# A change to a kernel

A Trainium2 kernel in raw Bass for eight cores. Each change is traced through the code before it is run; then its result is given, and at the end why.

## The inputs

From the reference program:

~~~python
D_MODEL = 1024
BATCH = 1
SEQ = 512
DEPTH = 1
CHUNK = 64
MIX_W = D_MODEL
GLA_HEADS = 4
GLA_DV = MIX_W // 2 // GLA_HEADS
GLA_DK = GLA_DV // 2
GLA_QK_W = GLA_HEADS * GLA_DK
GLA_V_W = GLA_HEADS * GLA_DV
GLA_RANK = 16
GLA_GATE_NORM = 16.0
ATT_HEADS = 8
ATT_DH = (MIX_W - GLA_V_W) // ATT_HEADS
ATT_W = ATT_HEADS * ATT_DH
BAND_CHUNKS = 8
BAND = (BAND_CHUNKS + 1) * CHUNK
REL_CLIP = 128
PEER_HEADS = 8
N_KEYS = 128
N_EXPERTS = N_KEYS * N_KEYS
PEER_DK = 256
PEER_TOPK = 16
PEER_BLOCK = 128
PLE_DIM = 256
RMS_EPS = 1e-6
SPLIT_SIZES = (GLA_QK_W, GLA_QK_W, GLA_V_W, GLA_RANK, GLA_V_W, ATT_W, ATT_W, ATT_W)
SPLIT_POINTS = tuple(int(v) for v in np.cumsum(SPLIT_SIZES)[:-1])
IN_W = sum(SPLIT_SIZES)
kernel_name = 'hybrid_gla_bandattn_peer_ple'
_drawn_inputs = setup_inputs
def setup_inputs(seed: int = 0) -> dict:
    key = jax.random.key(seed)
    ks = jax.random.split(key, 20)
    nrm = jax.random.normal
    D = D_MODEL
    return {
        'x': nrm(ks[0], (BATCH, SEQ, D), jnp.float32),
        'p': nrm(ks[1], (DEPTH, BATCH, SEQ, PLE_DIM), jnp.float32),
        'norm_mix': 1.0 + 0.02 * nrm(ks[2], (DEPTH, D), jnp.float32),
        'w_in': nrm(ks[3], (DEPTH, D, IN_W), jnp.float32) * D ** -0.5,
        'gla_gate_w2': nrm(ks[4], (DEPTH, GLA_RANK, GLA_QK_W), jnp.float32) * GLA_RANK ** -0.5,
        'gla_gate_b': 0.1 * nrm(ks[5], (DEPTH, GLA_QK_W), jnp.float32),
        'gla_head_norm': 1.0 + 0.02 * nrm(ks[6], (DEPTH, GLA_DV), jnp.float32),
        'rel_bias': 0.1 * nrm(ks[7], (DEPTH, ATT_HEADS, 2 * REL_CLIP + 1), jnp.float32),
        'w_out': nrm(ks[8], (DEPTH, MIX_W, D), jnp.float32) * MIX_W ** -0.5,
        'norm_ffn': 1.0 + 0.02 * nrm(ks[9], (DEPTH, D), jnp.float32),
        'peer_wq': nrm(ks[10], (DEPTH, D, PEER_HEADS * PEER_DK), jnp.float32) * D ** -0.5,
        'peer_subkeys': nrm(ks[11], (DEPTH, PEER_HEADS, 2, N_KEYS, PEER_DK // 2), jnp.float32) * (PEER_DK // 2) ** -0.5,
        'peer_u': nrm(ks[12], (DEPTH, N_EXPERTS, D), jnp.float32) * D ** -0.5,
        'peer_v': nrm(ks[13], (DEPTH, N_EXPERTS, D), jnp.float32) * PEER_HEADS ** -0.5,
        'norm_ple': 1.0 + 0.02 * nrm(ks[14], (DEPTH, D), jnp.float32),
        'w_ple_gate': nrm(ks[15], (DEPTH, D, D), jnp.float32) * D ** -0.5,
        'w_ple': nrm(ks[16], (DEPTH, PLE_DIM, D), jnp.float32) * PLE_DIM ** -0.5,
        'final_norm': 1.0 + 0.02 * nrm(ks[17], (D,), jnp.float32),
    }
def setup_inputs(seed=0):
    import zlib
    import numpy as np
    out = dict(_drawn_inputs(seed))
    spreads = {}
    factors = {'gla_head_norm': 3.385,
     'rel_bias': 4.03,
     'norm_ple': 193.778,
     'final_norm': 23.755,
     'norm_ffn': 3.591}
    for name, (base, spread) in spreads.items():
        noise = np.random.default_rng([zlib.crc32(name.encode()), seed]).standard_normal(out[name].shape)
        drawn = base * np.exp(spread * noise) if base else spread * noise
        out[name] = __import__('jax').numpy.asarray(drawn.astype(out[name].dtype))
    for name, factor in factors.items():
        out[name] = (out[name] * factor).astype(out[name].dtype)
    return out
~~~

## The kernel

This version passes the check below. Parts that the changes do not touch are left out, as marked.

~~~python
import numpy as np
import concourse.bass as bass
from concourse import mybir
F32 = mybir.dt.float32
F32R = mybir.dt.float32r
I32 = mybir.dt.int32
U32 = mybir.dt.uint32
ALU = mybir.AluOpType
ACT = mybir.ActivationFunctionType
AX = mybir.AxisListType
P = 128
CORES = 8
SEQ, D = 512, 1024
NT, ND = SEQ // P, D // P
CHUNK = 64
OWN = SEQ - CHUNK
GLA_HEADS, GLA_DK, GLA_DV, RANK = 4, 64, 128, 16
QK_W, V_W = GLA_HEADS * GLA_DK, GLA_HEADS * GLA_DV
NP = GLA_HEADS // 2
ATT_HEADS, ATT_DH = 8, 64
# ... lines 21 to 29 left out
PH, NKEYS, TOPK, DK = 8, 128, 16, 128
N_EXPERTS = NKEYS * NKEYS
ROUNDS = PH // 2
PAIRS = ROUNDS * TOPK
PLE = 256
KE = PLE // P
# ... lines 36 to 38 left out
UC = 256
U_GK, U_GQ, U_AK, U_AQ, U_GV, U_OG, U_AV = 0, 1, (2, 4), (3, 5), 6, 8, 10
U_OUT, U_WQ, U_GATE = 12, 16, 24
N_UNITS = 28
RAW, SPLIT = 4, 3
LAST = N_UNITS - 1
BY_POOL = (3, 7, 9)
LENT, BY_SEQ = 14, range(U_WQ, U_WQ + 2)
BY_PARTS = U_WQ
WHOLE = range(U_WQ + 2, U_GATE)
MADE = (*range(15), 16, 15, 17, *range(U_GATE, N_UNITS))
# ... lines 50 to 56 stand in the diff
class Banks:
    def __init__(self, nc, banks):
        self.banks = banks
        self.full = [nc.alloc_semaphore(f"bank_full{b}") for b in range(len(banks))]
        self.free = [nc.alloc_semaphore(f"bank_free{b}") for b in range(len(banks))]
        self.jobs, self.uses, self.next = {}, [0] * len(banks), 0
# ... lines 63 to 68 stand in the diff
    def all_read(self, b):
        return self.free[b], self.uses[b]
    def at(self, name):
        return self.banks[self.jobs[name][0]]
    def is_free(self, name):
        b, n = self.jobs[name]
        return self.free[b], n
    def is_full(self, name):
        b, n = self.jobs[name]
        return self.full[b], n + 1
    def was_read(self, name):
        b, n = self.jobs[name]
        return self.free[b], n + 1
    def made(self, name):
        return self.full[self.jobs[name][0]], 1
    def read(self, name):
        return self.free[self.jobs[name][0]], 1
class Chain:
    def __init__(self, eng, sem):
        self.eng, self.sem, self.n = eng, sem, 0
# ... lines 89 to 91 left out
    def wait(self, n=None):
        self.eng.wait_ge(self.sem, self.n if n is None else n)
def build(nc, ins, out):
    sem = nc.alloc_semaphore
# ... lines 96 to 98 left out
    cursor = [base]
    def room(kib):
        at = cursor[0]
# ... lines 102 to 104 left out
    def at(name, shape, offset, dt=F32):
        return nc.alloc_sbuf_tensor_at(name, shape, dt, offset=offset)
    def own(name, shape, dt=F32):
        n = 4
        for s in shape[1:]:
            n *= s
        return at(name, shape, room((n + 31) // 32 * 32 / 1024), dt)
    KB = 1024
    a = room(48)
    XH, XL = at("xg_t_high", [P, ND, SEQ], a, F32R), at("xg_t_low", [P, ND, SEQ], a + 16 * KB, F32R)
    XT, VG, VA = at("x_t", [P, ND, SEQ], a + 32 * KB), \
# ... lines 116 to 122 stand in the diff
    KG, XF = at("gla_k_t", [P, NP, SEQ], b + 8 * KB), at("xf", [P, D], b + 8 * KB)
    OT = at("out_t", [P, ND, CHUNK], b + 8 * KB)
# ... lines 125 to 127 left out
    HF, HG = at("h_final_t", [P, ND, CHUNK], b + 16 * KB), at("h_final_gained_t", [P, ND, CHUNK], b + 18 * KB)
    c = room(16)
    BIAS, keys_t = at("bias", [P, HP, SEQ], c), at("keys_t", [P, 2 * PH, NKEYS], c)
    S = at("att_scores", [P, HP, SEQ], c + 8 * KB)
    mask = at("valid", [P, SEQ], c + 8 * KB)
    GLR = at("glr_t", [P, SEQ], c + 10 * KB)
# ... lines 134 to 143 stand in the diff
    wl = [own(f"w_low{j}", [P, ND, UC], F32R) for j in range(SPLIT)]
    wh.append(at("w_high_lent", [P, ND, UC], b + 8 * KB, F32R))
# ... lines 146 to 152 left out
    ident, dup, ones = own("ident", [P, P]), own("dup", [P, P]), own("ones", [P, SEQ])
    causal = own("causal", [P, CHUNK], I32)
    eps = own("eps", [P, 1])
    raw_last, gain_t = own("w_raw_last", [P, ND, UC]), own("gains_t", [P, 4 * ND])
    x2_at = cursor[0]
    X2 = own("own_split", [P, ND, 2 * CHUNK], F32R)
# ... lines 159 to 164 left out
    MT = own("mixed_t", [P, ND, CHUNK])
    parted_at = cursor[0]
# ... lines 167 to 174 stand in the diff
    QH = at("att_q_high", [P, HP, P], rm_at, F32R)
    RM, w2 = own("gla_rms", [P, QK_W]), own("gate_w2", [P, QK_W])
    assert cursor[0] >= mixed_end
    HT = own("h_gained_t", [P, ND, CHUNK])
# ... lines 179 to 181 left out
    R2 = [own("halves01", [P, 2 * UC]), at("halves23", [P, 2 * UC], silu_at)]
    R = [R2[j // 2][:, j % 2 * UC:(j % 2 + 1) * UC] for j in range(4)]
# ... lines 184 to 186 left out
    w_emb = [at("w_ple0", [P, D], b + 16 * KB), own("w_ple1", [P, D])]
    p_t = own("p_t", [P, KE, CHUNK])
# ... lines 189 to 194 stand in the diff
    best, nbest = own("best", [P, ROUNDS, TOPK]), own("neg_best", [P, ROUNDS])
    pos, posf, exf = own("pos", [P, TOPK], U32), own("pos_f", [P, TOPK]), own("expert_f", [P, TOPK])
    expert, last_parts = own("expert", [P, PAIRS], U32), own("last_expert_parts", [P, 2 * PARTED], U32)
    gate, gsum, ginv = own("gate", [P, PAIRS]), own("gate_sum", [P, ROUNDS]), own("gate_inv", [P, ROUNDS])
    acts, gel = own("acts", [P, PAIRS]), own("gelu", [P, PAIRS])
    bank = [nc.alloc_psum_tensor(f"bank{j}", [P, SEQ], F32) for j in range(8)]
    acc = bank[PSUM_RING:]
    ps = Banks(nc, bank)
    early = ["gk0", "gk1", "glr", "gq", "ak0", "rb", "ak1", "z0", "z1", "aq0", "gq_t", "ak2", "ak3", "aq1", ("gv", 0, 0),
             "aq0_t", "aq1_t"] + [("gv", 0, t) for t in range(1, NT)] + ["gla_s0", "gla_s1"] + \
        [("score", h) for h in range(HP)] + [("gv", 1, t) for t in range(NT)] + ["og0", "og1", "gla_o", ("av", 0, 0), "og_t"] + \
# ... lines 206 to 229 stand in the diff
    s_at0, s_mx, s_p, s_ri, s_pn = sem("gla_scores_cleared"), sem("att_max"), sem("att_exp"), sem("att_rinv_made"), \
        sem("att_normalised")
    s_sq, s_mt, s_mh, s_m2 = sem("gla_squared"), sem("gla_out_steps"), sem("mixed_high"), sem("mixed_split_made")
    s_sg, s_x2h, s_x2l = sem("out_gate_scaled"), sem("own_high"), sem("own_low")
    s_best, s_gexp, s_gate, s_idx, s_sel = sem("best_found"), sem("gate_exp_made"), sem("gate_steps"), \
        sem("experts_found"), sem("select_steps")
# ... lines 236 to 242 stand in the diff
    def low_done(n):
        mine = [k for k in MADE[:MADE.index(n) + 1] if (k in BY_POOL) == (n in BY_POOL)]
# ... lines 245 to 266 left out
    unit_last = ["gk1", "gq", "ak1", "aq0", "ak3", "aq1", ("gv", 0, NT - 1), ("gv", 1, NT - 1), "og0", "og1",
                 ("av", 0, NT - 1), ("av", 1, NT - 1)] + [f"wo{k}" for k in range(4)] + \
# ... lines 269 to 275 stand in the diff
        return k - o if o <= k < o + 6 else k % 2
    def was_folded(k):
# ... lines 278 to 280 left out
    with nc.Block() as block:
        @block.sync
        def _(sp):
            def unit(n):
                if n == BY_VALUES[0]:
                    sp.wait_ge(*ps.is_full("gla_o"))
                elif n in BY_KEYS:
                    sp.wait_ge(*ps.is_full("pv"))
                elif n == BY_MIXED[0]:
                    sp.wait_ge(*ps.is_full("wo3"))
# ... lines 291 to 297 stand in the diff
                    sp.wait_ge(*ps.was_read("og_t"))
                elif n >= RAW and n != LAST and n not in BY_SPARE:
                    sp.wait_ge(*low_done(before(n, raw_slot)))
                for d, to in raw_parts(n):
                    sp.dma_start(to.rearrange("p k n -> p (k n)"), ins["weights"][n, :, d.start * UC:d.stop * UC])\
                        .then_inc(s_raw[raw_slot(n)], 16)
# ... lines 304 to 335 left out
            for k in range(KE):
                sp.dma_start(w_emb[k][:], ins["w_ple"][:, k * D:(k + 1) * D]).then_inc(s_emb, 16)
            for n in range(U_AV, U_OUT):
                unit(n)
            for h in range(HP):
                sp.wait_ge(*ps.was_read(("score", h)))
# ... lines 342 to 349 stand in the diff
                sp.wait_ge(s_out, half + 1)
                sp.dma_start(out[:, half * SEQ // 2:(half + 1) * SEQ // 2], OT[:, mine, :].rearrange("p d t -> p (d t)"))\
                    .then_inc(s_stored, 16)
            sp.wait_ge(s_stored, 32)
        @block.gpsimd
        def _(pool):
# ... lines 356 to 372 left out
            def low(n):
                pool.wait_ge(*high_done(n))
# ... lines 375 to 385 stand in the diff
                nc.gpsimd.tensor_scalar(BIAS[:, h, 0:FAR], mask[:, 0:FAR], bias_far[:, h:h + 1], None, ALU.add)\
                    .then_inc(s_biased, 1)
                nc.gpsimd.tensor_tensor(BIAS[:, h, FAR:SEQ], BIAS[:, h, FAR:SEQ], mask[:, FAR:SEQ], ALU.add)\
# ... lines 389 to 406 stand in the diff
                    pool.wait_ge(s_val, j - RING + 1)
                if j < PAIRS - PARTED:
                    nc.gpsimd.indirect_dma_start(row[j % RING][:], None, ins["uv"], bass.IndirectOffsetOnAxis(
                        ap=expert[:, j:j + 1], axis=0)).then_inc(s_row[j % RING], 16)
# ... lines 411 to 424 left out
        def _(pe):
# ... lines 426 to 444 left out
            def halves(name, n, split, first=0, end=ND):
                if first == 0:
                    pe.wait_ge(*low_done(n))
                    pe.wait_ge(*ps.is_free(name))
                o, s = ps.at(name)[:, 0:UC], slot(n)
                for d in range(first, end):
                    mm(o, split[:, d, :], wh[s][:, d, :], start=(d == 0), stop=False)
                    last = mm(o, split[:, d, :], wl[s][:, d, :], start=False, stop=(d == ND - 1))
                if end == ND:
                    last.then_inc(*ps.made(name))
            def fold_t(name, k, part0=0, free=True):
                pe.wait_ge(*ps.was_read(parts[k]))
                if free:
                    pe.wait_ge(*ps.is_free(name))
                for i in range(2):
                    last = mm(ps.at(name)[:, (part0 + i) * CHUNK:(part0 + i + 1) * CHUNK], R[buffer(k)][:, i * P:(i + 1) * P],
                              dup[:, 0:CHUNK], start=True, stop=True)
                return last
# ... lines 463 to 560 left out
                    last = nc.tensor.transpose(ps.at(("p_t", h))[:, tok[t]], S[:, h, tok[t]], ident[:])
# ... lines 562 to 565 left out
            for h in range(HP):
                if h % 2 == 0:
                    for t in range(NT):
                        pe.wait_ge(*ps.was_read(("av", h // 2, t)))
                pe.wait_ge(*ps.was_read(("p_t", h)))
                for t in range(NT):
                    last = mm(ps.at("pv")[:, h * P:(h + 1) * P], VA[:, t, h * P:(h + 1) * P], PT[:, h, tok[t]],
# ... lines 573 to 583 stand in the diff
            halves("wo1", U_OUT + 1, M2, GLA_HEADS)
            add_t(0)
            halves("wo2", U_OUT + 2, M2, GLA_HEADS // 2)
            add_t(1)
# ... lines 588 to 593 stand in the diff
            halves(("wq", 0, 1), U_WQ + 1, X2, 0, ND // 2)
            pe.wait_ge(s_x2l, 3)
            for half in range(2):
                halves(("wq", 0, half), U_WQ + half, X2, ND // 2, ND - 2)
            pe.wait_ge(s_x2l, 4)
# ... lines 599 to 621 left out
            def query(r, half, side):
# ... lines 623 to 629 left out
                if side == 1:
# ... lines 631 to 661 stand in the diff
            for side in range(2):
                query(1, 1, side)
            for r in range(ROUNDS):
                for i in range(TOPK):
# ... lines 666 to 687 stand in the diff
                pe.wait_ge(s_hs, k + 1)
                for d in (2 * k, 2 * k + 1):
                    last = mm(ps.at("final")[:, 0:CHUNK], ones[:, 0:P], HS[:, d, :], start=(d == 0), stop=(d == ND - 1))
                if k == 3:
                    last.then_inc(*ps.made("final"))
            def fold_gate(k):
                fold_t(f"g{k}_t", 11 + k).then_inc(*ps.made(f"g{k}_t"))
            pe.wait_ge(s_x2l, 5)
# ... lines 696 to 701 stand in the diff
            fold_gate(0)
# ... lines 703 to 711 left out
        def _(act):
            A = nc.scalar.activation
# ... lines 714 to 736 left out
            def halves(name, **factor):
                k = parts.index(name)
                act.wait_ge(*ps.is_full(name))
                if before(k, buffer) is not None:
                    act.wait_ge(*was_folded(before(k, buffer)))
                A(R[buffer(k)][:], ps.at(name)[:, 0:UC], ACT.Copy, **factor).then_inc(*ps.read(name))
# ... lines 743 to 790 left out
            def value_rows(v, half, t):
                name, to = (v, half, t), VG if v == "gv" else VA
                act.wait_ge(*ps.is_full(name))
# ... lines 794 to 800 stand in the diff
            for i in range(2):
                act.wait_ge(*ps.was_read(f"aq{i}_t"))
            A(QH[:], QBD[:], ACT.Copy).then_inc(s_kqh, 1)
# ... lines 804 to 831 left out
            act.wait_ge(*ps.is_full("pv"))
            for par in range(2):
                mine = slice(par * ATT_DH, (par + 1) * ATT_DH)
                A(M2[mine, GLA_HEADS:ND, 0:CHUNK],
# ... lines 836 to 845 stand in the diff
                act.wait_ge(*ps.was_read(f"wo{k}_t"))
                A(X2[:, 2 * k:2 * k + 2, 0:CHUNK], HT[:, 2 * k:2 * k + 2, :], ACT.Copy).then_inc(s_x2h, 1)
            def query_t(r, half):
                act.wait_ge(*ps.is_full(("q_t", r, half)))
                if r:
                    act.wait_ge(*ps.is_full(("sc", r - 1)))
                A(QT[:, 2 * half:2 * half + 2, :], ps.at(("q_t", r, half))[:, 0:P].rearrange("p (s t) -> p s t", s=2),
                  ACT.Copy).then_inc(*ps.read(("q_t", r, half)))
# ... lines 854 to 861 left out
            for half in range(2):
                halves(("wq", 0, half))
# ... lines 864 to 873 stand in the diff
                  accum_out=gsum[:, r:r + 1]).then_inc(s_gexp, 1)
            gate_exp(0)
            act.wait_ge(*ps.is_full("value"))
            A(value[:].rearrange("p d t -> p (d t)"), ps.at("value")[:], ACT.Copy).then_inc(*ps.read("value"))
            for r in range(ROUNDS):
                for i in range(TOPK):
# ... lines 880 to 888 left out
                    for n, where in ((U_GATE, (1, 14)), (U_GATE + 1, (3, 0)), (U_GATE + 2, (3, 3)), (LAST, (3, 6))):
                        for half in range(2):
# ... lines 891 to 919 stand in the diff
        @block.vector
        def _(dve):
# ... lines 922 to 937 left out
            def invert(k):
                dve.wait_ge(s_rms, k + 1)
                V_.reciprocal(rstd[:, k:k + 1], rms[:, k:k + 1]).then_inc(s_rstd, 1)
                dve.wait_ge(s_rstd, k + 1)
# ... lines 942 to 989 left out
            V_.scalar_tensor_tensor(out=QG[:], in0=ps.at("gq_t")[:, 0:P].rearrange("p (m t) -> p m t", m=NP),
                                    scalar=GLA_DK ** -0.5, in1=RB[:, OWN:SEQ].unsqueeze(1).broadcast_to([P, NP, CHUNK]),
                                    op0=ALU.mult, op1=ALU.mult).then_inc(*ps.read("gq_t"))
# ... lines 993 to 1103 left out
            for par in range(2):
                mine = slice(par * ATT_DH, (par + 1) * ATT_DH)
                dve.wait_ge(s_mh, 2 + par)
                last = V_.tensor_tensor(M2[mine, GLA_HEADS:ND, CHUNK:2 * CHUNK],
                                        ps.at("pv")[mine, :].rearrange("p (h t) -> p h t", h=HP)
                                        [:, :, par * CHUNK:(par + 1) * CHUNK],
                                        M2[mine, GLA_HEADS:ND, 0:CHUNK].bitcast(F32), ALU.subtract)
# ... lines 1111 to 1128 stand in the diff
                if k == 1:
                    low(BY_SEQ[1])
# ... lines 1131 to 1199 left out
            def gates(r):
                dve.wait_ge(s_gexp, r + 1)
                V_.reciprocal(ginv[:, r:r + 1], gsum[:, r:r + 1]).then_inc(s_gate, 1)
                dve.wait_ge(s_gate, 2 * r + 1)
                g = gate[:, r * TOPK:(r + 1) * TOPK]
                V_.tensor_scalar(g, g, ginv[:, r:r + 1], None, ALU.mult).then_inc(s_gate, 1)
                dve.wait_ge(s_gate, 2 * r + 2)
# ... lines 1207 to 1213 stand in the diff
                V_.scalar_tensor_tensor(out=u, in0=u, scalar=1.0, in1=XF[:], op0=ALU.mult, op1=ALU.mult,
                                        accum_out=acts[:, j:j + 1]).then_inc(s_dot, 1)
# ... lines 1216 to 1222 stand in the diff
            found(0, 1, 2)
            found(0, 2, FOUND)
# ... lines 1225 to 1233 stand in the diff
            for r in range(ROUNDS):
                for i in range(TOPK):
# ... lines 1236 to 1253 left out
                            gates(r + 1)
                    for n, where in ((U_GATE, (2, 2)), (U_GATE + 1, (3, 2)), (U_GATE + 2, (3, 5)), (LAST, (3, 8))):
# ... lines 1256 to 1278 stand in the diff
            dve.wait_ge(s_hg, ND)
            for half in range(2):
                mine = slice(half * ND // 2, (half + 1) * ND // 2)
                V_.tensor_tensor(OT[:, mine, :], HG[:, mine, :], final[:].unsqueeze(1).broadcast_to([P, ND // 2, CHUNK]),
                                 ALU.mult).then_inc(s_out, 1)
_SHAPES = {
# ... lines 1285 to 1291 stand in the diff
    import concourse.bacc as bacc
    from concourse.bass_utils import run_bass_kernel_spmd
    nc = bacc.Bacc("TRN2", target_bir_lowering=False, num_devices=CORES, dynamic_dma_scratch_size=4096)
    ins = {n: nc.dram_tensor(n, s, F32, kind="ExternalInput").ap() for n, s in _SHAPES.items()}
# ... lines 1296 to 1303 left out
    wq = np.asarray(peer_wq)[0].reshape(D, 2, ROUNDS, UC).transpose(0, 2, 1, 3).reshape(D, PH * UC)
# ... lines 1305 to 1311 left out
    shared = {
# ... lines 1313 to 1316 left out
        "head_norm": np.asarray(gla_head_norm)[0].reshape(P, 1),
        "bias_near": by_pair(table[:, where]),
# ... lines 1319 to 1324 stand in the diff
        "w_ple": np.ascontiguousarray(rows(np.asarray(w_ple)[0])).reshape(P, KE * D),
    }
    seq, emb = np.asarray(x)[0], np.asarray(p)[0, 0]
    in_maps = []
    for core in range(CORES):
        seen = (core + 1) * CHUNK
        pad = SEQ - seen
        own = emb[core * CHUNK:seen].T
        valid = np.zeros((1, SEQ), np.float32)
        valid[:, :pad] = NEG
        mine = np.concatenate([np.zeros((pad, D), seq.dtype), seq[:seen]])
# ... lines 1336 to 1345 left out
~~~

## The check

Each version is built for the chip and then run in the instruction-level simulator with its race detector on. The run must end, and the outputs must be finite and agree with the reference within bounds. A version can fail by a data race, a semaphore race, a deadlock, NaN or inf, wrong values, a read of memory that it has not written, or a refusal by the build. The simulator fills memory that was never written with NaN and refuses most reads of bytes that still belong to an earlier tile. The race detector takes semaphore waits and drains, with what follows from them, as order. Queue order serves between TensorE's matmuls and transposes, except in the row-tile case below; on another engine it does not order a compute instruction's write after an earlier compute instruction's read, whatever the distance. It also counts as data races, when nothing orders them, two engines on one PSUM bank and 32-partition quadrant, reads included; two matmuls from different row tiles of one tiling mode into one bank and quadrant; and two Pool instructions in which different Q7 cores both read or both write the same 16 partitions, the cores being counted from each operand's start partition. A wait on an engine's compute instruction covers its earlier compute instructions. Most reads of SBUF or PSUM bytes last written under another tensor's name are refused, padding included.

## Change 1, to the kernel above

~~~diff
--- before.py
+++ after.py
@@ -50,7 +50,7 @@
 BY_VALUES, BY_SPARE, BY_MIXED, BY_KEYS = range(U_WQ + 2, U_WQ + 3), range(U_WQ + 3, U_WQ + 4), range(U_GATE, U_GATE + 2), range(U_GATE + 2, U_GATE + 3)
 G_MIX, G_FFN, G_PLE, G_FINAL = 0, ND, 2 * ND, 3 * ND
 FOUND = TOPK // 2
-RING, DIAGS, H_ROW, VALUE_ROW = 6, 4, 3, 4
+RING, DIAGS, GAIN_ROW, VALUE_ROW = 6, 4, 5, 4
 PARTED = 2
 PSUM_RING = 6
 WARM = 4
@@ -63,6 +63,9 @@
     def plan(self, names, ring):
         for name in names:
             b = self.next % ring
+            if name is None:
+                self.next = b + 1
+                continue
             self.jobs[name] = (b, self.uses[b])
             self.uses[b] += 1
             self.next = b + 1
@@ -116,7 +119,7 @@
         at("gla_values", [P, NT, V_W], a + 32 * KB), at("att_values", [P, NT, ATT_W], a + 40 * KB)
     KH = at("att_k_high", [P, HP, SEQ], a + 40 * KB, F32R)
     row = [at(f"expert_row{j}", [P, 2 * D], a + 8 * KB * j) for j in range(RING)]
-    H0, H = at("h_mixed", [P, D], a + 8 * KB * H_ROW), at("h", [P, D], a + 8 * KB)
+    GR, XROW = at("gain_rows", [P, D], a + 8 * KB * GAIN_ROW), at("x_own_rows", [P, D], a + 8 * KB * GAIN_ROW + 4 * KB)
     b = room(20)
     XR = [at(f"x_rows{t}", [P, D], b + (0, 4, 12, 16)[t] * KB) for t in range(NT)]
     KT, KL, PT = at("att_k_t", [P, HP, SEQ], b), at("att_k_low", [P, HP, SEQ], b, F32R), at("att_p_t", [P, HP, SEQ], b)
@@ -134,10 +137,10 @@
     w_rank, WR = at("w_rank", [P, ND, RANK], c + 12 * KB), at("w_rank_split", [P, ND, P // RANK, RANK], c, F32R)
     causal_f = at("causal_f", [P, CHUNK], c + 14 * KB)
     QT, rest = at("peer_q_t", [P, 4, CHUNK], c + 8 * KB), at("rest", [P, 2, NKEYS], c + 9 * KB)
-    diag = [at(f"diag{j}", [P, P], c + 10 * KB + j * KB // 2) for j in range(DIAGS)]
-    Z = [at(f"ple_gate{j}", [P, 2, CHUNK], c + (8 + j) * KB) for j in range(2)]
+    diag = [at(f"diag{j}", [P, CHUNK], c + 10 * KB + j * KB // 4) for j in range(DIAGS)]
+    Z = [at(f"ple_gate{j}", [P, 2, CHUNK], c + 8 * KB + j * KB // 2) for j in range(4)]
     value = at("ple_value_t", [P, ND, CHUNK], c + 12 * KB)
-    XI, HS = at("x_own_t", [P, ND, CHUNK], c + 14 * KB), at("h_final_squares_t", [P, ND, CHUNK], c + 14 * KB)
+    HS = at("h_squares_t", [P, ND, CHUNK], c + 14 * KB)
     raw_at = cursor[0]
     raw = [own(f"w_raw{j}", [P, ND, UC]) for j in range(RAW)]
     wh = [own(f"w_high{j}", [P, ND, UC], F32R) for j in range(SPLIT)]
@@ -167,8 +170,7 @@
     RB = own("rstd_rows", [P, SEQ])
     QC = own("own_sums", [P, NP, 2, CHUNK])
     QG, Q2 = own("gla_q", [P, NP, CHUNK]), own("gla_q_scaled", [P, NP, 2, CHUNK])
-    XO = own("x_own_gained_t", [P, ND, CHUNK])
-    XI_IN = at("x_own_t_in", [P, ND, CHUNK], cursor[0])
+    XI = own("x_own_t", [P, ND, CHUNK])
     QL = at("att_q_low", [P, HP, P], cursor[0], F32R)
     QBD = own("att_q_blocks", [P, HP, P])
     rm_at = cursor[0]
@@ -189,6 +191,7 @@
     nmax, rsum, rinv = own("att_nmax", [P, HP]), own("att_rsum", [P, HP]), own("att_rinv", [P, HP])
     ssq, rms, rstd = own("ssq", [P, NT + 2]), own("rms", [P, NT + 2]), own("rstd", [P, NT + 2])
     iota = own("iota", [P, NCAND])
+    ssq_half, sum_t, gate_rstd = own("own_ssq", [P, 2]), own("h_ssq_t", [P, CHUNK]), own("gate_rstd", [P, CHUNK])
     final, table_probe = own("final_rstd", [P, CHUNK]), own("table_probe", [P, 1])
     top, idx = own("top", [P, 2, TOPK]), own("top_idx", [P, 2, TOPK], U32)
     cv, cr, ce = own("cand_values", [P, NCAND]), own("cand_rest", [P, NCAND]), own("cand_experts", [P, NCAND])
@@ -206,24 +209,26 @@
         [("av", 0, 1), "gla_ssq", ("av", 0, 2), ("av", 0, 3)] + [("p_t", h) for h in range(HP)] + \
         [("av", 1, t) for t in range(NT)] + ["pv"]
     ps.plan(early, len(bank))
-    late = ["wo0", "wo1", "wo0_t", "wo2", "wo1_t", "wo3", "wo2_t", ("wq", 0, 0), ("wq", 0, 1), "wo3_t",
-            ("q_t", 0, 0), ("q_t", 0, 1), ("sc", 0), "gain0", "gain1", "value"]
+    late = ["wo0", "wo1", "wo0_t", "wo2", "wo1_t", "wo3", "wo2_t", "h0", ("wq", 0, 0), ("wq", 0, 1), "wo3_t",
+            ("q_t", 0, 0), ("q_t", 0, 1), None, ("sc", 0), "h1", "value"]
     for r in range(1, ROUNDS):
         late += [("q_t", r, 0), ("q_t", r, 1), ("sc", r)]
-    ps.plan(late + ["g0", "g1", "g2", "g3", "g0_t", "g1_t", "g2_t", "g3_t", "final"], PSUM_RING)
+    ps.plan(late + ["g0", "ssq", "g1", "g2", "g3", "g0_t", "g1_t", "g2_t", "g3_t", "final"], PSUM_RING)
     s_xt, s_x, s_gain, s_rank, s_small = [sem(f"x_t_loaded{d}") for d in range(ND)], \
         [sem(f"x_loaded{t}") for t in range(NT)], sem("gains_t_loaded"), sem("rank_loaded"), sem("small_loaded")
     s_raw0, s_hi0, s_lo0 = [sem(f"first_raw_loaded{i}") for i in range(3)], sem("first_high"), sem("first_low")
     s_bias, s_xi, s_keys, s_emb, s_pt_in = sem("bias_loaded"), sem("x_own_loaded"), sem("keys_loaded"), \
         sem("w_ple_loaded"), sem("p_loaded")
-    s_h0, s_h0_used = sem("h_mixed_copied"), sem("h_mixed_used")
-    s_xi_moved, s_hmade = sem("x_own_moved"), sem("h_made")
+    s_rows = sem("own_rows_loaded")
+    s_kept, s_hmade = sem("h_kept"), sem("h_made")
+    s_sq_t, s_sum_t, s_gate_rstd, s_z = sem("h_squared"), sem("h_ssq_made"), sem("gate_rstd_made"), sem("ple_gate_scaled")
+    s_zv = sem("ple_gate_valued")
     s_raw = [sem(f"raw_loaded{j}") for j in range(len(raw))]
     s_hi, s_gate_hi, s_lo_pool, s_lo_dve = sem("weights_high"), sem("gate_weights_high"), sem("weights_low_pool"), sem("weights_low_dve")
     s_const, s_dconst, s_biased, s_iota = sem("pool_consts"), sem("dve_consts"), sem("bias_masked"), sem("iota_made")
     s_ssq, s_rms, s_rstd, s_rd = sem("ssq_made"), sem("rms_made"), sem("rstd_made"), sem("rstd_diag_made")
-    s_xh, s_xl, s_wr, s_own, s_xo = sem("xg_t_high_made"), sem("xg_t_low_made"), sem("rank_weights_split"), \
-        sem("own_split_made"), sem("x_own_gained")
+    s_xh, s_xl, s_wr, s_own = sem("xg_t_high_made"), sem("xg_t_low_made"), sem("rank_weights_split"), \
+        sem("own_split_made")
     s_kqh, s_kql = sem("att_k_q_high"), sem("att_k_q_low")
     s_gz, s_w2 = sem("glr_split_made"), sem("gate_w2_split")
     s_chain_a, s_chain_d, s_kq = sem("gate_chain_act"), sem("gate_chain_dve"), sem("gla_k_q_scaled")
@@ -236,7 +241,6 @@
     s_row = [sem(f"expert_row_in{j}") for j in range(RING)]
     s_last_u, s_last_idx = [sem(f"last_expert_u_in{k}") for k in range(PARTED)], sem("last_expert_parts_found")
     s_dot, s_gelu, s_diag, s_val = sem("acts_made"), sem("gelu_made"), sem("diag_made"), sem("rows_added")
-    s_acc_a, s_acc_d, s_ht = sem("experts_added_act"), sem("experts_added_dve"), sem("h_transposed")
     s_gm, s_hf, s_hs, s_hg = sem("ple_gated"), sem("h_final"), sem("h_final_squared"), \
         sem("h_final_gained")
     s_table, s_final, s_out, s_stored = sem("tables_in"), sem("final_rstd_made"), sem("out_made"), sem("out_stored")
@@ -269,7 +273,7 @@
         [("wq", 0, half) for half in range(2)] + [("q_t", r, half) for r in range(1, ROUNDS) for half in range(2)] + \
         [f"g{k}" for k in range(4)]
     parts = ["gq", "aq0", "aq1", "og0", "og1"] + [u for n, u in enumerate(unit_last) if n >= U_OUT and n not in WHOLE]
-    folds = ["gq_t", "aq0_t", "aq1_t", "og_t", "og_t"] + [f"wo{k}_t" for k in range(4)] + \
+    folds = ["gq_t", "aq0_t", "aq1_t", "og_t", "og_t"] + [None] * 4 + \
         [("q_t", 0, half) for half in range(2)] + [f"g{k}_t" for k in range(4)]
     def buffer(k):
         o = parts.index("wo0")
@@ -291,7 +295,7 @@
                     sp.wait_ge(s_x2l, 4)
                 elif n == BY_MIXED[1]:
                     sp.wait_ge(s_x2l, 4)
-                    sp.wait_ge(s_xi_moved, 1)
+                    sp.wait_ge(s_kept, 1)
                     sp.wait_ge(*ps.is_full(("q_t", 0, 1)))
                 elif n == BY_PARTS:
                     sp.wait_ge(*ps.is_full("og1"))
@@ -342,8 +346,14 @@
             sp.dma_start(keys_t[:].rearrange("p u n -> p (u n)"), ins["keys_t"]).then_inc(s_keys, 16)
             for n in (*range(U_OUT, U_WQ), BY_VALUES[0], BY_PARTS):
                 unit(n)
-            sp.dma_start(XI_IN[:].rearrange("p d t -> p (d t)"), ins["x_own_t"]).then_inc(s_xi, 16)
-            for n in (U_WQ + 1, BY_SPARE[0], U_WQ + 4, U_WQ + 5, LAST, *BY_KEYS, U_WQ + 6, U_WQ + 7, *BY_MIXED):
+            sp.dma_start(XI[:].rearrange("p d t -> p (d t)"), ins["x_own_t"]).then_inc(s_xi, 16)
+            for n in (U_WQ + 1, BY_SPARE[0], U_WQ + 4, U_WQ + 5, LAST):
+                unit(n)
+            sp.wait_ge(*ps.is_full("pv"))
+            for half in range(2):
+                sp.dma_start(XROW[half * CHUNK:(half + 1) * CHUNK, :], ins["x"][OWN:SEQ, :]).then_inc(s_rows, 16)
+            sp.dma_start(GR[:], ins["gain_ffn"].broadcast_to([P, D])).then_inc(s_rows, 16)
+            for n in (*BY_KEYS, U_WQ + 6, U_WQ + 7, *BY_MIXED):
                 unit(n)
             for half in range(2):
                 mine = slice(half * ND // 2, (half + 1) * ND // 2)
@@ -375,11 +385,6 @@
                 s = slot(n)
                 nc.gpsimd.tensor_tensor(wl[s][:], raw[raw_slot(n)][:], wh[s][:].bitcast(F32), ALU.subtract)\
                     .then_inc(s_lo_pool, 1)
-            pool.wait_ge(s_gain, 16)
-            for d in range(ND):
-                pool.wait_ge(s_xt[d], 16)
-                nc.gpsimd.tensor_scalar(XO[:, d, :], XT[:, d, OWN:SEQ], gain_t[:, G_FFN + d:G_FFN + d + 1], None, ALU.mult)\
-                    .then_inc(s_xo, 1)
             low(3)
             pool.wait_ge(s_bias, 48)
             for h in range(HP):
@@ -389,18 +394,14 @@
                     .then_inc(s_biased, 1)
             low(7)
             low(9)
-            pool.wait_ge(s_xi, 16)
-            pool.wait_ge(*ps.is_full("wo2"))
-            nc.gpsimd.tensor_copy(XI[:], XI_IN[:]).then_inc(s_xi_moved, 1)
             for j in range(PAIRS):
                 if j == 0:
                     pool.wait_ge(*ps.is_full(("wq", 0, 1)))
                 if j < 3 or j % FOUND == 0:
                     pool.wait_ge(s_idx, j + 1 if j < 2 else j // FOUND * FOUND + FOUND)
-                if j == H_ROW:
-                    pool.wait_ge(s_h0_used, 1)
+                if j == GAIN_ROW:
                     for g in range(2):
-                        pool.wait_ge(*ps.was_read(f"gain{g}"))
+                        pool.wait_ge(*ps.was_read(f"h{g}"))
                 if j == VALUE_ROW:
                     pool.wait_ge(*ps.is_full(unit_last[BY_VALUES[0]]))
                 elif j >= RING:
@@ -573,11 +574,34 @@
                               start=(t == 0), stop=(t == NT - 1))
             last.then_inc(*ps.made("pv"))
             def add_t(k):
-                fold_t(f"wo{k}_t", 5 + k).then_inc(*ps.made(f"wo{k}_t"))
+                pe.wait_ge(*ps.was_read(f"wo{k}"))
+                pe.wait_ge(*ps.is_free(f"wo{k}_t"))
+                o = ps.at(f"wo{k}_t")
+                mm(o[:, 0:P], ident[:], XI[:, 2 * k:2 * k + 2, :].rearrange("p d t -> p (d t)"), start=True, stop=False)
+                for i in range(2):
+                    last = mm(o[:, i * CHUNK:(i + 1) * CHUNK], R[buffer(5 + k)][:, i * P:(i + 1) * P], dup[:, 0:CHUNK],
+                              start=False, stop=(i == 1))
+                last.then_inc(*ps.made(f"wo{k}_t"))
+            def kept_t():
+                for g in range(2):
+                    pe.wait_ge(*ps.all_read(PSUM_RING + g))
+                    mm(acc[g][:, 0:UC], ident[:], XI[:, 4 * g:4 * g + 4, :].rearrange("p d t -> p (d t)"), start=True, stop=False)
+                for d in range(ND):
+                    last = mm(acc[d // 4][:, d % 4 * CHUNK:(d % 4 + 1) * CHUNK],
+                              R[buffer(5 + d // 2)][:, d % 2 * P:(d % 2 + 1) * P], dup[:, 0:CHUNK], start=False, stop=False)
+                last.then_inc(s_kept, 1)
+            def own_rows(g):
+                pe.wait_ge(*ps.is_free(f"h{g}"))
+                for k in (2 * g, 2 * g + 1):
+                    pe.wait_ge(*ps.was_read(f"wo{k}"))
+                mm(ps.at(f"h{g}")[:], dup[:], R2[g][:], start=True, stop=False).then_inc(s_hmade, 1)
+                pe.wait_ge(s_rows, 48)
+                mm(ps.at(f"h{g}")[:], ident[:], XROW[:, g * SEQ:(g + 1) * SEQ], start=False, stop=True).then_inc(*ps.made(f"h{g}"))
             pe.wait_ge(s_m2, 1)
             halves("wo0", U_OUT, M2, 0, GLA_HEADS)
             halves("wo1", U_OUT + 1, M2, 0, GLA_HEADS)
             halves("wo2", U_OUT + 2, M2, 0, GLA_HEADS // 2)
+            pe.wait_ge(s_xi, 16)
             pe.wait_ge(s_m2, 2)
             pe.wait_ge(*ps.was_read("pv"))
             halves("wo0", U_OUT, M2, GLA_HEADS)
@@ -588,6 +612,7 @@
             halves("wo3", U_OUT + 3, M2, 0, ND // 2)
             add_t(2)
             halves("wo3", U_OUT + 3, M2, ND // 2)
+            own_rows(0)
             pe.wait_ge(s_x2l, 2)
             halves(("wq", 0, 0), U_WQ, X2, 0, ND // 2)
             add_t(3)
@@ -631,31 +656,10 @@
                     last.then_inc(*ps.made(name))
             query_t()
             key_scores(0)
-            pe.wait_ge(s_xi_moved, 1)
-            for g in range(2):
-                pe.wait_ge(*ps.all_read(PSUM_RING + g))
-                for half in range(2):
-                    for d in range(4):
-                        last = mm(acc[g][half * CHUNK:(half + 1) * CHUNK, d * P:(d + 1) * P], XI[:, 4 * g + d, :], ident[:],
-                                  start=(d == 0), stop=False)
-            for g in range(2):
-                for k in (2 * g, 2 * g + 1):
-                    pe.wait_ge(*ps.was_read(f"wo{k}"))
-                mm(acc[g][:], dup[:], R2[g][:], start=False, stop=True).then_inc(s_hmade, 1)
-            for g in range(2):
-                name = f"gain{g}"
-                pe.wait_ge(*ps.is_free(name))
-                for d in range(4):
-                    c = G_FFN + 4 * g + d
-                    last = mm(ps.at(name)[:, d * P:(d + 1) * P], gain_t[:, c:c + 1].broadcast_to([P, P]), ident[:],
-                              start=True, stop=True)
-                last.then_inc(*ps.made(name))
+            own_rows(1)
+            kept_t()
             for side in range(2):
                 query(1, 0, side)
-            for g in range(2):
-                pe.wait_ge(s_h0, g + 1)
-                last = mm(acc[g][:], ident[:], H0[:, g * SEQ:(g + 1) * SEQ], start=True, stop=False)
-            last.then_inc(s_h0_used, 1)
             pe.wait_ge(s_emb, 16 * KE)
             pe.wait_ge(s_pt_in, 16)
             embed()
@@ -666,22 +670,15 @@
                     j = r * TOPK + i
                     pe.wait_ge(s_row[j % RING], 16 * (j // RING + 1))
                     pe.wait_ge(s_diag, j + 1)
-                    for half in range(2):
-                        last = mm(acc[half][:], diag[j % DIAGS][:], row[j % RING][:, D + half * SEQ:D + (half + 1) * SEQ],
-                                  start=False, stop=(j == PAIRS - 1))
-                        if half or j == PAIRS - 1:
-                            last.then_inc(s_val, 1)
+                    for d in range(ND):
+                        last = mm(acc[d // 4][:, d % 4 * CHUNK:(d % 4 + 1) * CHUNK], row[j % RING][:, D + d * P:D + (d + 1) * P],
+                                  diag[j % DIAGS][:], start=False, stop=(j == PAIRS - 1 and d % 4 == 3))
+                    last.then_inc(s_val, 1)
                     if r + 1 < ROUNDS:
                         if r and i < 4:
                             query(r + 1, i // 2, i % 2)
                         elif i == 5:
                             key_scores(r + 1)
-            for g in range(2):
-                pe.wait_ge(s_acc_d if g else s_acc_a, 1)
-                for d in range(4):
-                    last = nc.tensor.transpose(acc[g][:, d * CHUNK:(d + 1) * CHUNK],
-                                               H[0:CHUNK, (4 * g + d) * P:(4 * g + d + 1) * P], ident[0:CHUNK, 0:CHUNK])
-                last.then_inc(s_ht, 1)
             def squares(k):
                 if k == 0:
                     pe.wait_ge(*ps.is_free("final"))
@@ -696,6 +693,9 @@
             halves("g0", U_GATE, X2, 0, ND // 2)
             pe.wait_ge(s_x2l, 6)
             halves("g0", U_GATE, X2, ND // 2)
+            pe.wait_ge(*ps.is_free("ssq"))
+            pe.wait_ge(s_sum_t, 1)
+            mm(ps.at("ssq")[:, 0:CHUNK], ones[:, 0:P], sum_t[:], start=True, stop=True).then_inc(*ps.made("ssq"))
             halves("g1", U_GATE + 1, X2)
             halves("g2", U_GATE + 2, X2)
             halves("g3", U_GATE + 3, X2, 0, 2)
@@ -794,7 +794,6 @@
                 A(to[:, t, half * UC:(half + 1) * UC], ps.at(name)[:, 0:UC], ACT.Copy, scale=rstd[:, t:t + 1]).then_inc(*ps.read(name))
             act.wait_ge(s_rstd, NT)
             value_rows("gv", 0, 0)
-            act.wait_ge(s_xo, ND)
             for h in range(HP):
                 act.wait_ge(*ps.was_read(f"ak{h}"))
             A(KH[:], KT[:], ACT.Copy).then_inc(s_kqh, 1)
@@ -836,10 +835,6 @@
                   ps.at("pv")[mine, :].rearrange("p (h t) -> p h t", h=HP)[:, :, par * CHUNK:(par + 1) * CHUNK], ACT.Copy)\
                     .then_inc(s_mh, 1)
             high(BY_SEQ[1])
-            def own_norm(k, h, junk):
-                A(junk, h[:], ACT.Square, accum_out=ssq[:, k:k + 1]).then_inc(s_ssq, 1)
-                act.wait_ge(s_ssq, k + 1)
-                A(rms[:, k:k + 1], ssq[:, k:k + 1], ACT.Sqrt, scale=1.0 / D, bias=eps[:]).then_inc(s_rms, 1)
             def own_high(k):
                 if k == 0:
                     act.wait_ge(*low_done(BY_PARTS))
@@ -864,10 +859,12 @@
             for half in range(2):
                 query_t(0, half)
             for g in range(2):
-                act.wait_ge(s_hmade, g + 1)
-                A(H0[:, g * SEQ:(g + 1) * SEQ], acc[g][:], ACT.Copy).then_inc(s_h0, 1)
-            act.wait_ge(s_h0, 2)
-            own_norm(NT, H0, XF[:])
+                act.wait_ge(*ps.is_full(f"h{g}"))
+                A(XF[:, g * SEQ:(g + 1) * SEQ], ps.at(f"h{g}")[:], ACT.Square, accum_out=ssq_half[:, g:g + 1]).then_inc(s_ssq, 1)
+            act.wait_ge(s_ssq, NT + 2)
+            A(rms[:, 0:2], ssq_half[:], ACT.Copy, accum_out=ssq[:, NT:NT + 1]).then_inc(s_ssq, 1)
+            act.wait_ge(s_ssq, NT + 3)
+            A(rms[:, NT:NT + 1], ssq[:, NT:NT + 1], ACT.Sqrt, scale=1.0 / D, bias=eps[:]).then_inc(s_rms, 1)
             def gate_exp(r):
                 act.wait_ge(s_best, r + 1)
                 A(gate[:, r * TOPK:(r + 1) * TOPK], best[:, r, :], ACT.Exp, scale=rstd[:, NT:NT + 1], bias=nbest[:, r:r + 1],
@@ -891,29 +888,30 @@
                             if where == (r, i - half):
                                 high_gate(n, half)
             act.wait_ge(s_val, PAIRS)
-            A(H[:, 0:SEQ], acc[0][:], ACT.Copy).then_inc(s_acc_a, 1)
             for g in range(2):
-                act.wait_ge(s_ht, g + 1)
                 A(X2[:, 4 * g:4 * g + 4, 0:CHUNK], acc[g][:, 0:UC].rearrange("p (d t) -> p d t", d=4), ACT.Copy)\
                     .then_inc(s_x2h, 1)
-            act.wait_ge(s_acc_d, 1)
-            own_norm(NT + 1, H, row[0][:, 0:D])
+            for g in range(2):
+                act.wait_ge(s_x2l, 4 + g + 1)
+                A(HS[:, 4 * g:4 * g + 4, :], acc[g][:, 0:UC].rearrange("p (d t) -> p d t", d=4), ACT.Square).then_inc(s_sq_t, 1)
             act.wait_ge(s_table, 1)
+            A(table_probe[:], eps[:], ACT.Sqrt).then_inc(s_table, 1)
+            halves("g0")
+            act.wait_ge(*ps.is_full("ssq"))
+            A(gate_rstd[:], ps.at("ssq")[:, 0:CHUNK], ACT.Sqrt, scale=1.0 / D, bias=eps[:]).then_inc(*ps.read("ssq"))
+            act.wait_ge(s_table, 2)
             A(table_probe[:], eps[:], ACT.Sigmoid).then_inc(s_table, 1)
             def sigmoid(k):
-                act.wait_ge(*ps.is_full(f"g{k}_t"))
-                if k >= 2:
-                    act.wait_ge(s_hf, k - 1)
-                A(Z[k % 2][:].rearrange("p d t -> p (d t)"), ps.at(f"g{k}_t")[:, 0:P], ACT.Sigmoid)\
-                    .then_inc(*ps.read(f"g{k}_t"))
-            act.wait_ge(s_rstd, NT + 2)
-            for k in range(4):
-                if k == 3:
-                    for earlier in range(3):
-                        sigmoid(earlier)
-                halves(f"g{k}", scale=rstd[:, NT + 1:NT + 2])
+                act.wait_ge(s_z, k + 1)
+                A(Z[k][:], Z[k][:], ACT.Sigmoid).then_inc(s_gm, 1)
+            for k in range(1, 3):
+                halves(f"g{k}")
+            for k in range(3):
+                sigmoid(k)
+                if k == 1:
+                    halves("g3")
             sigmoid(3)
-            act.wait_ge(s_table, 2)
+            act.wait_ge(s_table, 3)
             A(table_probe[:], eps[:], ACT.Sqrt).then_inc(s_table, 1)
             act.wait_ge(*ps.is_full("final"))
             A(final[:], ps.at("final")[:, 0:CHUNK], ACT.Sqrt, scale=1.0 / D, bias=eps[:]).then_inc(*ps.read("final"))
@@ -1111,18 +1109,15 @@
                 last.then_inc(*(ps.read("pv") if par else (s_m2, 1)))
             low(15)
             def add_t(k):
-                name = f"wo{k}_t"
-                dve.wait_ge(*ps.is_full(name))
-                for d in (2 * k, 2 * k + 1):
-                    o = ps.at(name)[:, (d % 2) * CHUNK:(d % 2 + 1) * CHUNK]
-                    last = V_.scalar_tensor_tensor(out=HT[:, d, :], in0=o, scalar=gain_t[:, G_FFN + d:G_FFN + d + 1],
-                                                   in1=XO[:, d, :], op0=ALU.mult, op1=ALU.add)
-                last.then_inc(*ps.read(name))
+                dve.wait_ge(*ps.is_full(f"wo{k}_t"))
+                mine = slice(2 * k, 2 * k + 2)
+                V_.tensor_tensor(HT[:, mine, :], ps.at(f"wo{k}_t")[:, 0:P].rearrange("p (d t) -> p d t", d=2),
+                                 gain_t[:, G_FFN + 2 * k:G_FFN + 2 * k + 2].unsqueeze(2).broadcast_to([P, 2, CHUNK]), ALU.mult)\
+                    .then_inc(*ps.read(f"wo{k}_t"))
             def own_low(k):
                 dve.wait_ge(s_x2h, k + 1)
                 V_.tensor_tensor(X2[:, 2 * k:2 * k + 2, CHUNK:2 * CHUNK], HT[:, 2 * k:2 * k + 2, :],
                                  X2[:, 2 * k:2 * k + 2, 0:CHUNK].bitcast(F32), ALU.subtract).then_inc(s_x2l, 1)
-            dve.wait_ge(s_xo, ND)
             for k in range(4):
                 add_t(k)
                 own_low(k)
@@ -1207,7 +1202,7 @@
             def weigh(j):
                 if j == 0:
                     for g in range(2):
-                        dve.wait_ge(*ps.was_read(f"gain{g}"))
+                        dve.wait_ge(*ps.was_read(f"h{g}"))
                 u = row[j % RING][:, 0:D]
                 dve.wait_ge(*((s_row[j % RING], 16 * (j // RING + 1)) if j < PAIRS - PARTED
                               else (s_last_u[j - PAIRS + PARTED], 16)))
@@ -1216,7 +1211,7 @@
                 if j >= DIAGS:
                     dve.wait_ge(s_val, j - DIAGS + 1)
                 dve.wait_ge(s_gelu, j + 1)
-                V_.tensor_scalar(diag[j % DIAGS][:], dup[:], gel[:, j:j + 1], gate[:, j:j + 1], ALU.mult, ALU.mult)\
+                V_.tensor_scalar(diag[j % DIAGS][:], dup[:, 0:CHUNK], gel[:, j:j + 1], gate[:, j:j + 1], ALU.mult, ALU.mult)\
                     .then_inc(s_diag, 1)
             best_keys(0)
             candidates(0)
@@ -1225,9 +1220,9 @@
             invert(NT)
             for g in range(2):
                 mine = slice(g * SEQ, (g + 1) * SEQ)
-                dve.wait_ge(*ps.is_full(f"gain{g}"))
-                V_.scalar_tensor_tensor(out=XF[:, mine], in0=H0[:, mine], scalar=rstd[:, NT:NT + 1],
-                                        in1=ps.at(f"gain{g}")[:], op0=ALU.mult, op1=ALU.mult).then_inc(*ps.read(f"gain{g}"))
+                dve.wait_ge(*ps.is_full(f"h{g}"))
+                V_.scalar_tensor_tensor(out=XF[:, mine], in0=ps.at(f"h{g}")[:], scalar=rstd[:, NT:NT + 1], in1=GR[:, mine],
+                                        op0=ALU.mult, op1=ALU.mult).then_inc(*ps.read(f"h{g}"))
             second_best(0)
             found(0, FOUND, TOPK)
             gates(0)
@@ -1256,23 +1251,37 @@
                         for half in range(2):
                             if where == (r, i - half):
                                 low_gate(n, half)
-            dve.wait_ge(s_val, PAIRS + 1)
-            V_.tensor_copy(H[:, SEQ:D], acc[1][:]).then_inc(s_acc_d, 1)
             for g in range(2):
                 dve.wait_ge(s_x2h, 4 + g + 1)
                 V_.tensor_tensor(X2[:, 4 * g:4 * g + 4, CHUNK:2 * CHUNK], acc[g][:, 0:UC].rearrange("p (d t) -> p d t", d=4),
                                  X2[:, 4 * g:4 * g + 4, 0:CHUNK].bitcast(F32), ALU.subtract).then_inc(s_x2l, 1)
-            invert(NT + 1)
-            dve.wait_ge(*ps.was_read("value"))
-            for k in range(4):
+            dve.wait_ge(s_sq_t, 2)
+            V_.tensor_reduce(sum_t[:], HS[:].rearrange("p d t -> p t d"), AX.X, ALU.add).then_inc(s_sum_t, 1)
+            dve.wait_ge(*ps.was_read("ssq"))
+            V_.reciprocal(gate_rstd[:], gate_rstd[:]).then_inc(s_gate_rstd, 1)
+            dve.wait_ge(s_gate_rstd, 1)
+            def gate_scaled(k):
+                dve.wait_ge(*ps.is_full(f"g{k}_t"))
+                V_.tensor_tensor(Z[k][:], ps.at(f"g{k}_t")[:, 0:P].rearrange("p (d t) -> p d t", d=2),
+                                 gate_rstd[:].unsqueeze(1).broadcast_to([P, 2, CHUNK]), ALU.mult).then_inc(s_z, 1)
+            def gated(k):
                 mine = slice(2 * k, 2 * k + 2)
-                dve.wait_ge(*ps.was_read(f"g{k}_t"))
-                V_.tensor_tensor(Z[k % 2][:], Z[k % 2][:], value[:, mine, :], ALU.mult).then_inc(s_gm, 1)
                 dve.wait_ge(s_gm, k + 1)
-                V_.tensor_tensor(HF[:, mine, :], Z[k % 2][:], acc[k // 2][:, k % 2 * P:(k % 2 + 1) * P]
-                                 .rearrange("p (d t) -> p d t", d=2), ALU.add).then_inc(s_hf, 1)
+                V_.tensor_tensor(Z[k][:], Z[k][:], value[:, mine, :], ALU.mult).then_inc(s_zv, 1)
+                dve.wait_ge(s_zv, k + 1)
+                V_.tensor_tensor(HF[:, mine, :], Z[k][:], acc[k // 2][:, k % 2 * P:(k % 2 + 1) * P].rearrange("p (d t) -> p d t", d=2),
+                                 ALU.add).then_inc(s_hf, 1)
                 dve.wait_ge(s_hf, k + 1)
                 V_.tensor_tensor(HS[:, mine, :], HF[:, mine, :], HF[:, mine, :], ALU.mult).then_inc(s_hs, 1)
+            dve.wait_ge(*ps.was_read("value"))
+            gate_scaled(0)
+            gate_scaled(1)
+            gated(0)
+            gate_scaled(2)
+            gated(1)
+            gate_scaled(3)
+            gated(2)
+            gated(3)
             dve.wait_ge(*ps.was_read("final"))
             V_.reciprocal(final[:], final[:]).then_inc(s_final, 1)
             dve.wait_ge(s_final, 1)
@@ -1285,7 +1294,7 @@
     "x": (SEQ, D), "x_t": (P, ND * SEQ), "valid": (1, SEQ), "weights": (N_UNITS, P, ND * UC), "w_rank": (P, ND * RANK),
     "gate_w2": (P, QK_W), "gate_b": (P, NP), "head_norm": (P, 1), "bias_near": (P, HP, NEAR), "bias_far": (P, HP),
     "gains_t": (P, 4 * ND), "x_own_t": (P, ND * CHUNK), "keys_t": (P, 2 * PH * NKEYS),
-    "uv": (N_EXPERTS, 2 * D), "p_t": (P, KE * CHUNK), "w_ple": (P, KE * D),
+    "uv": (N_EXPERTS, 2 * D), "gain_ffn": (1, D), "p_t": (P, KE * CHUNK), "w_ple": (P, KE * D),
 }
 def kernel(x, p, norm_mix, w_in, gla_gate_w2, gla_gate_b, gla_head_norm, rel_bias, w_out, norm_ffn, peer_wq, peer_subkeys,
            peer_u, peer_v, norm_ple, w_ple_gate, w_ple, final_norm):
@@ -1319,6 +1328,7 @@
         "bias_far": by_pair(np.repeat(table[:, 2 * REL_CLIP:], CHUNK, axis=1)).reshape(P, HP),
         "gains_t": np.concatenate([np.asarray(g).reshape(ND, P).T for g in (norm_mix, norm_ffn, norm_ple, final_norm)],
                                   axis=1),
+        "gain_ffn": np.asarray(norm_ffn).reshape(1, D),
         "keys_t": np.ascontiguousarray(np.asarray(peer_subkeys)[0].reshape(2 * PH, NKEYS, DK).transpose(2, 0, 1))
         .reshape(P, 2 * PH * NKEYS),
         "uv": np.concatenate([np.asarray(peer_u)[0], np.asarray(peer_v)[0]], axis=1),
~~~

### Trace

1. Hunks in order.
- Constants: `GAIN_ROW` 5 replaces `H_ROW` 3.
- `plan`: `None` skips a bank.
- `GR` at a+40 KB and `XROW` at a+44 KB replace `H0` and `H`.
- `diag` is [P,64]. Four `Z` tiles start at c+8 KB. `HS` no longer shares c+14 KB with `XI`.
- `XI` takes `XO`'s 2 KB. `ssq_half`, `sum_t` and `gate_rstd` are new.
- `late` gains `h0`, `h1`, `None` and `ssq`. Semaphores are swapped, and `folds` gets four `None`.
- SP: `s_kept` wait, direct `XI` load, three `s_rows` DMAs.
- Pool: `XO` and the `XI` copy go; row 5 gets the wait.
- PE: `add_t`, `kept_t`, `own_rows`, expert sums made transposed, `ssq`.
- ACT: half sums, squares, gate order. DVE: `add_t`, `XF`, final chain.
- Host: `gain_ffn`.

2. Banks. `early` holds 48 names on ring 8, so `next` is 8 and `late` starts at 8%6=2. Result: wo0 2, wo1 3, wo0_t 4, wo2 5, wo1_t 0, wo3 1, wo2_t 2, h0 3, wq00 4, wq01 5, wo3_t 0, q_t00 1, q_t01 2, skip 3, sc0 4, h1 5, value 0. Then q_t1 takes 1 and 2, sc1 3; round 2 takes 4, 5, 0; round 3 takes 1, 2, 3. After them g0 4, ssq 5, g1 0, g2 1, g3 2, g0_t 3, g1_t 4, g2_t 5, g3_t 0, final 1. `acc` keeps 6 and 7. The skip stops sc0 from queueing on bank 3 behind h0. h0 is freed by DVE before round 1's `sc` needs bank 3.

3. Do ACT and DVE collide on the h banks? ACT squares h0 and h1, then makes `rms`. DVE reads them after `invert(NT)`, which waits `s_rms`. DVE's read increments the free semaphore. Ordered.

4. `GR` and `XROW` lie on `att_values` and `att_k_high`. SP waits `ps.is_full("pv")`, after PE's last read of `VA`; the scores came earlier. PE waits `s_rows` 48, the full total of three DMAs, and only then completes h{g}, so DVE's read of `GR` follows through that. The two halves of `XROW` cover partitions 0..127. Pool's row 5 gather waits `was_read` of h0 and h1. Closed.

5. Can `s_rows` deadlock PE at `own_rows(0)`? SP must pass units 17, 19, 20, 21 and 27 first. Their raw slots need at most the lows of units up to 15 or 17. PE has finished wo3 by then, so low 15 is done. Unit 17's low is DVE work at k==1, after `add_t(1)`, which PE has issued. Nothing there waits for PE work behind `own_rows(0)`. The slot functions are left out, but no printed cycle exists.

6. `XI`. The DMA writes it under its own name; PE waits `s_xi` 16 before any `add_t`. In `add_t(0)`, `ident` starts the group over 128 columns and the two folds add with start=False, giving x+out. DVE multiplies by `G_FFN` gain, equal to the former gained sum. `gain_t` was previously read by DVE without a new wait here; `s_xo` used to cover it. Its arrival is also implied for DVE through the gained `XH` and `XL`, though those lines are left out. Unit 25, which formerly waited for `XI_IN`'s reader, waits `s_kept`, given after PE's last `XI` read. Unit 24 waits only wo3 and `s_x2l` 4; its exact place is in left-out lines.

7. `XT`: without Pool's reader, the removed `s_xo` wait before `KH` protected only that reader. Closes.

8. `folds` holds `None` for wo0..wo3. Buffers: g0 is k=11, buffer 1, whose previous user is wo1. `was_folded` is left out. The old last reader of these buffers was the `s_hmade` matmul, not the `_t` fold, and `s_hmade` has no other printed waiter, so a special case there is consistent. `kept_t` reads R after `s_hmade` fires. Is g0's write to R[1] then a race? ACT has waited `s_val` PAIRS, from a PE matmul after `kept_t`. Ordered.

9. `kept_t`: `acc[g]` gets 256 columns with start=True; folds land at d%4*64 with start=False. Expert matmul: row[:, 128 columns] stationary, `diag` [P,64] moving, output [128 features, 64 tokens]. diag[p,t] is nonzero where p%64==t, so both head halves sum into the right token. The bank × quadrant rule of the Trainium skill's page "PSUM — Partial Sum Buffer" is kept: one start per bank, nothing later clears it.

10. `s_val` is now 1 per j, total 64. `weigh` waits j-3 for diag reuse, and Pool j-5; ACT's last wait is 64. All match.

11. Norm sums. `s_ssq` reaches NT+2 by the squares, NT+3 by the accumulated Copy. The Copy's junk goes to `rms[:, 0:2]`, whose DVE reads were covered by ACT's earlier `s_rstd` NT wait. `XF` as junk: unit 14's lent weights at b+8 KB were last read by wo2, before h0. Closed.

12. Final chain. ACT copies acc0 and acc1 and increments `s_x2h` to 5 and 6; DVE subtracts to `s_x2l` 5 and 6. ACT squares acc0 after 5, while DVE may be on acc1: different banks. DVE waits `s_sq_t` 2, reduces to `sum_t`, PE sums with `ones`, ACT takes the root. DVE overwrites `HS` later, behind `was_read("ssq")`, which follows `s_sum_t`. `gate_rstd` is inverted in place with a wait.

13. Gate order. ACT: g0, ssq, g1, g2, sigmoid 0 and 1, g3, sigmoid 2 and 3. DVE: scale 0, 1, gated 0, scale 2, gated 1, scale 3, gated 2, 3. Sigmoid 1 needs `s_z` 2, needing g1_t, whose g1 is already read. Scale 3 needs g3_t; ACT reads g3 after sigmoid 1, fine. `squares(2)` ahead of `fold_gate(3)` in PE's left-out lines, for one, would close a cycle; the print does not show it. `s_table` runs 1, 2, 3 with matching waits.

14. `Z` tiles of 512 bytes fill c+8..c+10 KB, over `QT` and `rest`, dead by then; `diag` ends at c+11 KB. DVE's operands take at most one from PSUM. SBUF grows by 32+256+256=544 bytes; the total cannot be formed.

15. The riskiest new access is row 5's gather over `GR` and `XROW`, closed by `pool.wait_ge(*ps.was_read(f"h{g}"))`. The remaining doubts sit in left-out lines: `was_folded`, the PE tail order, unit 24's place. No printed line gives a fault, so a pass is forecast.

Verdict before the run: it passes the check (chance of passing: 77 in 100).

### Result

The version passed the check. It also gave the right result on a Trainium2 chip.

## Why change 1 passed

A near version failed with a data race:

~~~text
PsumBankConflict: PSUM bank conflict (core 0): DVE READ(bank7) and the earlier PE WRITE(bank7) both use PSUM bank 7, partitions 0-31, and nothing orders them: the earlier instruction is PE instruction #779 and engine DVE is only synchronized with PE instructions through #764.
Prior Instruction I-1534 :  PE Matmult out=[dt.float32@bank7_set+192:[[512, 128], [1, 64]]] in=[dt.float32@dup_122_set:[[128, 128], [1, 64]], dt.float32@halves01_151_set+384:[[512, 128], [1, 128]]] start_tensor_calc=False stop_tensor_calc=True tile_size=(128, 128) tile_position=(0, 0)  update:S[mixed_added]++1
[cut]
~~~

From that version to this one (the hunks that bear on the fault; 14 others are left out):

~~~diff
--- before.py
+++ after.py
@@ -53,5 +53,5 @@
 RING, DIAGS, GAIN_ROW, VALUE_ROW = 6, 4, 5, 4
 PARTED = 2
-PSUM_RING = 7
+PSUM_RING = 6
 WARM = 4
 class Banks:
@@ -199,5 +202,5 @@
     acts, gel = own("acts", [P, PAIRS]), own("gelu", [P, PAIRS])
     bank = [nc.alloc_psum_tensor(f"bank{j}", [P, SEQ], F32) for j in range(8)]
-    acc = bank[PSUM_RING]
+    acc = bank[PSUM_RING:]
     ps = Banks(nc, bank)
     early = ["gk0", "gk1", "glr", "gq", "ak0", "rb", "ak1", "z0", "z1", "aq0", "gq_t", "ak2", "ak3", "aq1", ("gv", 0, 0),
@@ -207,5 +210,6 @@
         [("av", 1, t) for t in range(NT)] + ["pv"]
     ps.plan(early, len(bank))
-    late = ["wo0", "wo1", "wo2", "wo3", ("wq", 0, 0), ("wq", 0, 1), "h0", ("q_t", 0, 0), ("q_t", 0, 1), ("sc", 0), "h1", "value"]
+    late = ["wo0", "wo1", "wo0_t", "wo2", "wo1_t", "wo3", "wo2_t", "h0", ("wq", 0, 0), ("wq", 0, 1), "wo3_t",
+            ("q_t", 0, 0), ("q_t", 0, 1), None, ("sc", 0), "h1", "value"]
     for r in range(1, ROUNDS):
         late += [("q_t", r, 0), ("q_t", r, 1), ("sc", r)]
@@ -570,12 +575,20 @@
             last.then_inc(*ps.made("pv"))
             def add_t(k):
-                mm(acc[:, k * P:(k + 1) * P], ident[:], XI[:, 2 * k:2 * k + 2, :].rearrange("p d t -> p (d t)"), start=True,
-                   stop=False)
                 pe.wait_ge(*ps.was_read(f"wo{k}"))
+                pe.wait_ge(*ps.is_free(f"wo{k}_t"))
+                o = ps.at(f"wo{k}_t")
+                mm(o[:, 0:P], ident[:], XI[:, 2 * k:2 * k + 2, :].rearrange("p d t -> p (d t)"), start=True, stop=False)
                 for i in range(2):
-                    d = 2 * k + i
-                    last = mm(acc[:, d * CHUNK:(d + 1) * CHUNK], R[buffer(5 + k)][:, i * P:(i + 1) * P], dup[:, 0:CHUNK],
+                    last = mm(o[:, i * CHUNK:(i + 1) * CHUNK], R[buffer(5 + k)][:, i * P:(i + 1) * P], dup[:, 0:CHUNK],
                               start=False, stop=(i == 1))
-                last.then_inc(s_mixed, 1)
+                last.then_inc(*ps.made(f"wo{k}_t"))
+            def kept_t():
+                for g in range(2):
+                    pe.wait_ge(*ps.all_read(PSUM_RING + g))
+                    mm(acc[g][:, 0:UC], ident[:], XI[:, 4 * g:4 * g + 4, :].rearrange("p d t -> p (d t)"), start=True, stop=False)
+                for d in range(ND):
+                    last = mm(acc[d // 4][:, d % 4 * CHUNK:(d % 4 + 1) * CHUNK],
+                              R[buffer(5 + d // 2)][:, d % 2 * P:(d % 2 + 1) * P], dup[:, 0:CHUNK], start=False, stop=False)
+                last.then_inc(s_kept, 1)
             def own_rows(g):
                 pe.wait_ge(*ps.is_free(f"h{g}"))
@@ -646,9 +658,7 @@
             key_scores(0)
             own_rows(1)
+            kept_t()
             for side in range(2):
                 query(1, 0, side)
-            pe.wait_ge(s_kept, 1)
-            pe.wait_ge(s_ht0, 4)
-            mm(acc[:], ident[:], HU[:].rearrange("p d t -> p (d t)"), start=True, stop=False)
             pe.wait_ge(s_emb, 16 * KE)
             pe.wait_ge(s_pt_in, 16)
@@ -1101,9 +1110,9 @@
             low(15)
             def add_t(k):
-                dve.wait_ge(s_mixed, k + 1)
+                dve.wait_ge(*ps.is_full(f"wo{k}_t"))
                 mine = slice(2 * k, 2 * k + 2)
-                V_.tensor_tensor(HT[:, mine, :], acc[:, k * P:(k + 1) * P].rearrange("p (d t) -> p d t", d=2),
+                V_.tensor_tensor(HT[:, mine, :], ps.at(f"wo{k}_t")[:, 0:P].rearrange("p (d t) -> p d t", d=2),
                                  gain_t[:, G_FFN + 2 * k:G_FFN + 2 * k + 2].unsqueeze(2).broadcast_to([P, 2, CHUNK]), ALU.mult)\
-                    .then_inc(s_ht0, 1)
+                    .then_inc(*ps.read(f"wo{k}_t"))
             def own_low(k):
                 dve.wait_ge(s_x2h, k + 1)
~~~

The easiest place to break is the overlap between PE's folds of the output projection and DVE's reads of them. DVE's `add_t(k)` reads PSUM while PE goes on to the next `k`.

Here each fold has a bank of its own turn: wo0_t on 4, wo1_t on 0, wo2_t on 2, wo3_t on 0. PE enters through `pe.wait_ge(*ps.is_free(f"wo{k}_t"))`. DVE waits `ps.is_full(f"wo{k}_t")` and frees the bank with `ps.read(f"wo{k}_t")`. The accumulators are filled apart from this: `kept_t` starts after `ps.all_read(PSUM_RING + g)`, and no printed reader touches `acc` before the last `s_val`.

The near version folded all four into one `acc`, bank 7. Its DVE waited only `s_mixed, k + 1`, and PE did not wait for the read in DVE's `add_t(0)` before the next fold. The message's write fits `k` = 1, `i` = 1: +192 is column 3·64, and `halves01`+384 is 256+128 in `R[1]`. The reader is likely DVE's `add_t(0)`, since DVE was synchronized only through #764. Its columns differ from those written.

The rule is bank × 32-partition quadrant, not address. It comes from the message and from the Trainium skill's page "PSUM — Partial Sum Buffer", which reports wrong data and an error on silicon for such overlap. The near version on a chip: not run.

The trace in hindsight. The forecast was right. Step 2 comes nearest to the deciding point: its bank list recounts correctly (48 early names, wo0 on 2, wo1_t on 0, wo3_t on 0, `acc` on 6 and 7). No step, however, tested DVE's read of one `wo{k}_t` against PE's next fold, which is what the near version got wrong. Step 3 tested only ACT's reads against DVE's on the h banks and noted that DVE's read frees the bank, and step 15 named a gather as the riskiest access.

Steps 5, 6, 8 and 13 rested partly on left-out lines: the raw slot functions, the makers of `XH` and `XL`, `was_folded` and PE's tail. The result settles those doubts for this version: no cycle and no reported race.

To carry over. When transposed partial sums move between shared and separate PSUM banks, check for each fold that PE's next write to that bank × quadrant waits for the other engine's read, even if the columns are disjoint.
